# A change to a kernel

A Trainium2 kernel in raw Bass. Each change is traced through the code before it is run; then its result is given, and at the end why.

## The inputs

From the reference program:

~~~python
D_MODEL = 1024
BATCH = 1
SEQ = 128
DEPTH = 1
DEC_BATCH = 1
DEC_SEQ = 512
PAST_LEN = 128
GRID_W = 64
N_HEADS = 8
QK_DIM = 64
V_DIM = 2 * QK_DIM
QK_COLS = N_HEADS * 2 * QK_DIM
V_COLS = N_HEADS * V_DIM
AXIS_DIM = QK_DIM // 2
ROPE_BASE = 10000.0
CONV_W = D_MODEL
CONV_K = 3
N_GROUPS = 4
EXPERTS_PER_GROUP = 4
N_EXPERTS = N_GROUPS * EXPERTS_PER_GROUP
TOP_K = 2
D_EXPERT = 512
Q_BLOCK = 128
IN_COLS = 3 * CONV_W + 2 * QK_COLS + V_COLS + 2 * D_MODEL
EPS = 1e-6
kernel_name = "hybrid_diffusion_conv_diffattn_hmoe_step"
_drawn_inputs = setup_inputs
def setup_inputs(seed: int = 0) -> dict:
    key = jax.random.key(seed)
    ks = jax.random.split(key, 32)
    f32 = jnp.float32
    def nrm(k, shape, scale=1.0):
        return jax.random.normal(k, shape, f32) * scale
    d = D_MODEL
    return {
        "x_prompt": nrm(ks[0], (BATCH, SEQ, d)),
        "x_sample": nrm(ks[1], (DEC_BATCH, DEC_SEQ, d)),
        "cache_k": nrm(ks[2], (DEC_BATCH, DEPTH, PAST_LEN, N_HEADS, 2, QK_DIM)),
        "cache_v": nrm(ks[3], (DEC_BATCH, DEPTH, PAST_LEN, N_HEADS, V_DIM)),
        "c": nrm(ks[4], (DEC_BATCH, d)),
        "c_ctx": nrm(ks[5], (d,)),
        "w_ada": nrm(ks[6], (DEPTH, d, 6 * d), d ** -0.5),
        "b_ada": nrm(ks[7], (DEPTH, 6 * d), 0.02),
        "norm1_g": 1.0 + nrm(ks[8], (DEPTH, d), 0.02),
        "w_in": nrm(ks[9], (DEPTH, d, IN_COLS), d ** -0.5),
        "conv_w": nrm(ks[10], (DEPTH, CONV_K, CONV_W), CONV_K ** -0.5),
        "w_conv_out": nrm(ks[11], (DEPTH, CONV_W, d), CONV_W ** -0.5),
        "q_norm_g": 1.0 + nrm(ks[12], (DEPTH, QK_DIM), 0.02),
        "k_norm_g": 1.0 + nrm(ks[13], (DEPTH, QK_DIM), 0.02),
        "lambda_q1": nrm(ks[14], (DEPTH, QK_DIM), 0.1),
        "lambda_k1": nrm(ks[15], (DEPTH, QK_DIM), 0.1),
        "lambda_q2": nrm(ks[16], (DEPTH, QK_DIM), 0.1),
        "lambda_k2": nrm(ks[17], (DEPTH, QK_DIM), 0.1),
        "subln_g": 1.0 + nrm(ks[18], (DEPTH, V_DIM), 0.02),
        "w_attn_out": nrm(ks[19], (DEPTH, V_COLS, d), V_COLS ** -0.5),
        "w_o": nrm(ks[20], (DEPTH, d, d), d ** -0.5),
        "norm2_g": 1.0 + nrm(ks[21], (DEPTH, d), 0.02),
        "w_grp": nrm(ks[22], (DEPTH, d, N_GROUPS), d ** -0.5),
        "b_grp": nrm(ks[23], (DEPTH, N_GROUPS), 0.01),
        "w_exp": nrm(ks[24], (DEPTH, d, N_EXPERTS), d ** -0.5),
        "b_exp": nrm(ks[25], (DEPTH, N_EXPERTS), 0.01),
        "w1": nrm(ks[26], (DEPTH, N_EXPERTS, d, D_EXPERT), d ** -0.5),
        "w3": nrm(ks[27], (DEPTH, N_EXPERTS, d, D_EXPERT), d ** -0.5),
        "w2": nrm(ks[28], (DEPTH, N_EXPERTS, D_EXPERT, d), D_EXPERT ** -0.5),
    }
def setup_inputs(seed=0):
    import zlib
    import numpy as np
    out = dict(_drawn_inputs(seed))
    spreads = {}
    factors = {'q_norm_g': 6.288,
     'k_norm_g': 2.826,
     'lambda_q1': 8.0,
     'lambda_q2': 4.457,
     'lambda_k2': 3.253,
     'subln_g': 13.319,
     'b_grp': 15.51,
     'b_exp': 14.283,
     'cache_k': 8.0,
     'cache_v': 8.0,
     'norm2_g': 3.943}
    for name, (base, spread) in spreads.items():
        noise = np.random.default_rng([zlib.crc32(name.encode()), seed]).standard_normal(out[name].shape)
        drawn = base * np.exp(spread * noise) if base else spread * noise
        out[name] = __import__('jax').numpy.asarray(drawn.astype(out[name].dtype))
    for name, factor in factors.items():
        out[name] = (out[name] * factor).astype(out[name].dtype)
    return out
~~~

## The kernel

This version passes the check below. Parts that the changes do not touch are left out, as marked.

~~~python
import math
from contextlib import ExitStack
import numpy as np
import concourse.bass as bass
from concourse import mybir
P = 128
D = 1024
N_LAT = 512
N_CTX = 128
T = N_LAT + N_CTX
NT = T // P
CTX = NT - 1
KT = D // P
HEADS = 8
QK = 64
# ... lines 16 to 20 left out
EXPERTS = 16
EGROUPS = 4
FF = 512
SLOTS = 128
SLOT_BITS = 7
CHUNKS = T // SLOTS
CH = 4096
PAIR_ROWS = 1024
PAIRS_ALL = 2 * PAIR_ROWS
W_SLOTS = 4
# ... lines 31 to 41 left out
ROWS = sum(n for _, n in ROW.values())
# ... lines 43 to 86 left out
    last = NT - 1
# ... lines 88 to 99 left out
XG = 4
def last_use(name):
    kind, n = name
# ... lines 103 to 106 left out
    if kind in ("conv", "attn"):
        return INDEX[({"conv": "cv", "attn": "at"}[kind], 4 * n + 3)]
    what, part = divmod(n, 2)
# ... lines 110 to 114 left out
def build(nc, io):
    f32, i32, u32 = mybir.dt.float32, mybir.dt.int32, mybir.dt.uint32
    ALU, ACT, AX = mybir.AluOpType, mybir.ActivationFunctionType, mybir.AxisListType.X
    mult, add, sub = ALU.mult, ALU.add, ALU.subtract
    with ExitStack() as ctx:
        def sb(name, cols, dt=f32, rows=P):
            return ctx.enter_context(nc.sbuf_tensor(name, [rows, cols], dt))
        def sem(name):
            return ctx.enter_context(nc.semaphore(name))
        ring = sb("weight_ring", W_SLOTS * CH)
        x_sb = sb("x", NT * D)
        cols = sb("cols", COLS)
        rows = sb("rows", ROWS)
        mod = sb("mod", 96)
        rwts = sb("router_weights", KT * 20)
        ident = sb("ident", P)
        ones = sb("ones", P)
        tri = sb("tri", P)
        silu_c = sb("silu_c", 16)
# ... lines 134 to 140 stand in the diff
        ropeS = sb("ropeS", 2 * 4 * 64)
        eps = sb("eps", 1)
        neglam = sb("neglam", 8)
        qkstat = sb("qkstat", 2 * 16)
        sm = sb("softmax_stats", 4 * 8)
        ostat = sb("ostat", 2 * NT * HEADS)
# ... lines 147 to 153 stand in the diff
        meta = sb("expert_counts", 48, i32)
        arena = sb("arena", 10240 + 17408)
        Z = 10240
        def at(off, n, rows_=P):
            return arena[0:rows_, off:off + n]
        hT = at(0, KT * T).rearrange("p (k t) -> p k t", k=KT)
        o_tok = at(5120, NT * D).rearrange("p (i n) -> p i n", i=NT)
        qT = at(Z, 2560).rearrange("p (h t) -> p h t", h=GROUP_HEADS)
        kT = at(Z + 2560, 3072).rearrange("p (h t) -> p h t", h=GROUP_HEADS)
        v_sb = at(Z + 5632, 3072).rearrange("p (i n) -> p i n", i=NT + 1)
        prob = [at(Z + 8704 + 1280 * b, 1280).rearrange("p (c k) -> p c k", c=2) for b in range(2)]
        amix = [at(Z + 11264 + 640 * b, 640) for b in range(2)]
        aT = [at(Z + 12544 + 640 * b, 640) for b in range(2)]
        qk_n = [at(Z + 13824 + 512 * b, 512) for b in range(2)]
        qk_s = [at(Z + 14848 + 512 * b, 512) for b in range(2)]
        qk_r = [at(Z + 15872 + 512 * b, 512) for b in range(2)]
# ... lines 170 to 175 stand in the diff
        PADW = T + 4
        t_cc = [at(Z + 10240 + 640 * b, 640) for b in range(2)]
        t_m = [at(Z + 11520 + PADW * b, PADW) for b in range(2)]
        t_cv = [at(Z + 12808 + 642 * b, 642) for b in range(2)]
        gate1 = at(Z + 10240, 2048).rearrange("p (v n) -> p v n", v=2)
        t_gc = at(Z + 14336, 640)
        t_ga = at(Z + 14976, 640)
        t_at = at(Z + 15616, 640)
        t_wo = at(Z + 16256, 512)
        mod2 = at(0, 4096).rearrange("p (s v n) -> p s v n", s=2, v=2)
        h2 = at(Z + 5120, NT * D).rearrange("p (i n) -> p i n", i=NT)
# ... lines 187 to 192 left out
        e_less, e_exp = at(Z + 15392, NT), at(Z + 15397, NT)
        sums = at(Z + 15402, 2 * NT)
        logitT = [at(Z + 15424 + P * b, P, 20) for b in range(2)]
        counts, over, scan, scan2 = at(Z + 15680, 16), at(Z + 15696, 16), at(Z + 15712, 32), at(Z + 15744, 32)
        down = [at(5120, CH), at(Z + 10240, CH)]
        slot_hot = [at(4096 + 512 * b, 2 * SLOTS).rearrange("p (j s) -> p j s", j=2) for b in range(2)]
        pair_hot = [at(4352 + 512 * b, 2 * EXPERTS * CHUNKS).rearrange("p (j e) -> p j e", j=2) for b in range(2)]
        xg = [at(1024 * b, 1024) for b in range(XG)]
        xgT = at(4096, 1024).rearrange("p (k s) -> p k s", k=KT)
# ... lines 202 to 212 stand in the diff
        def col(name):
# ... lines 214 to 220 stand in the diff
            return w[:, 512 * n:512 * (n + 1)].rearrange("(k p) n -> p k n", p=P)
        def up_src(w, e):
            return w[e].rearrange("(k p) n -> p k n", p=P)
        def down_src(e):
            return io["w2"][e].rearrange("(k p) n -> p k n", p=P)
        s_cols, s_rows, s_rope, s_rwts = sem("cols_loaded"), sem("rows_loaded"), sem("rope_loaded"), sem("router_loaded")
        s_x = sem("x_loaded")
        s_kc = [sem(f"cached_k_loaded{g}") for g in range(GROUPS)]
        s_vc = [sem(f"cached_v_loaded{g}") for g in range(GROUPS)]
        s_w = [sem(f"weights_loaded{s}") for s in range(W_SLOTS)]
        s_job = sem("psum_job_done")
        s_emptied = {"dve": sem("emptied_by_dve"), "act": sem("emptied_by_act")}
        s_pool, s_dve, s_act = sem("pool_steps"), sem("dve_steps"), sem("act_steps")
        s_const = sem("constants_made")
        s_silu, s_siluc = sem("silu_act"), sem("silu_c_made")
        s_mod1 = sem("mod1_ready")
        s_xss, s_xsd, s_xrs, s_xn = sem("x_squares"), sem("x_sqrt"), sem("x_rstd"), sem("xn_ready")
        s_lamx, s_lame = sem("lam_sums"), sem("lam_exp")
        s_ropek = sem("rope_tables")
        s_sq, s_ss, s_sd, s_zn, s_m1, s_zr = (sem(n) for n in ("qk_squares", "qk_sums", "qk_sqrt", "qk_normed", "qk_cos_part", "qk_roped"))
        s_nk, s_nv = sem("new_k_stored"), sem("new_v_stored")
        s_tail = sem("first_scores_tail")
        s_scores, s_max, s_exp, s_mix = sem("scores"), sem("maxes"), sem("exps"), sem("mixed_probs")
        s_aTp, s_aT, s_pv, s_o = sem("probs_transposed"), sem("probsT_copied"), sem("pv_done"), sem("o_copied")
        s_oss, s_osd, s_on = sem("o_squares"), sem("o_sqrt"), sem("o_normed")
        s_rowpack, s_rowsT, s_rowsout = sem("rowpack_ready"), sem("rowsT_copied"), sem("rows_stored")
        s_g1rows, s_m2rows, s_g2rows = sem("gate1_rows"), sem("mod2_rows"), sem("gate2_rows")
        s_uT, s_ccp = sem("conv_ready"), sem("cc_ready")
        s_gc, s_ga, s_mixT = sem("gate_conv"), sem("gate_attn"), sem("merged")
        s_x2 = sem("x2_ready")
        s_x2ss, s_x2sum, s_x2sd, s_h2, s_h2out = sem("x2_squares"), sem("x2_sums"), sem("x2_sqrt"), sem("h2_ready"), sem("h2_stored")
        s_rpart = sem("router_bias_parts")
        s_rexp_in, s_rexp, s_mask, s_hot = sem("route_exp_in"), sem("route_exp"), sem("masks_ready"), sem("one_hots_ready")
        s_ramp, s_table, s_pairs, s_meta = sem("ramp_made"), sem("table_summed"), sem("slot_pairs_ready"), sem("meta_ready")
        s_slot = sem("slot_tokens_ready")
# ... lines 256 to 268 stand in the diff
            eng.wait_ge(s_emptied[who], count)
        def job_done(eng, kind, n):
            eng.wait_ge(s_job, INDEX[(kind, n)] + 1)
        def job_psum(kind, n):
            return pair[INDEX[(kind, n)] % PAIRS]
        def more_chunks(eng, body):
            eng.wait_ge(s_meta, 1)
            total = eng.value_load(meta[0:1, 32:33], min_val=0, max_val=EXPERTS * CHUNKS)
# ... lines 277 to 284 left out
        def _(sp):
            sp.dma_start(cols[:, :], io["cols"]).then_inc(s_cols, 16)
            sp.dma_start(rows[:, :], io["rows"].to_broadcast([P, ROWS])).then_inc(s_rows, 16)
# ... lines 288 to 292 left out
            sp.dma_start(x_sb[:, 0:4 * D].rearrange("p (i n) -> p i n", i=4), io["x_sample"].rearrange("(i p) n -> p i n", p=P)).then_inc(s_x, 16)
            sp.dma_start(x_sb[:, 4 * D:], io["x_prompt"]).then_inc(s_x, 16)
            for n in range(1, 4):
                load_chunk(n)
            sp.dma_start(ropet, io["rope"]).then_inc(s_rope, 16)
            sp.dma_start(rwts[:, :], io["w_route"]).then_inc(s_rwts, 16)
# ... lines 299 to 301 left out
            sp.dma_start(rows_dram, rowpackT[:, :]).then_inc(s_rowsout, 16)
            sp.wait_ge(s_rowsout, 16)
# ... lines 304 to 314 left out
                for v in range(2):
                    mod_row(mod2[:, s, v, :], 2 * (s + 1) + v).then_inc(s_m2rows, 16)
            def load_gate_up(e, b):
                for j, w in enumerate((io["w1"], io["w3"])):
                    sp.dma_start(gu_slot[2 * b + j].rearrange("p (k n) -> p k n", k=KT), up_src(w, e)).then_inc(s_wgu[b], 16)
# ... lines 320 to 328 stand in the diff
            load_down(0, 0)
            emptied(sp, INDEX[("wo", 2 * NT - 1)])
            load_down(1, 1)
            sp.wait_ge(s_h2out, 16 * NT)
            for v in range(2):
                mod_row(gate2[:, v, :], 6 + v).then_inc(s_g2rows, 16)
            with sp.Fori(0, (EXPERTS - 2) // 2) as it:
# ... lines 336 to 363 stand in the diff
        def _(pool):
            steps = [0]
            def link(ins):
                steps[0] += 1
                ins.then_inc(s_pool, 1)
                pool.wait_ge(s_pool, steps[0])
            nc.gpsimd.memset(ones[:, :], 1.0).then_inc(s_const, 1)
            link(nc.gpsimd.memset(ident[:, :], 0.0))
            nc.gpsimd.affine_select(out=ident[:, :], in_=ident[:, :], compare_op=ALU.not_equal, fill=1.0, base=0,
                                    pattern=[[-1, P]], channel_multiplier=1).then_inc(s_const, 1)
# ... lines 374 to 379 stand in the diff
                which, i = divmod(zz, NT)
                b = z % 2
                if zz == 0:
                    if g:
                        emptied(pool, INDEX[("kcT", g - 1)])
                        pool.wait_ge(s_pv, 20 * g)
                    pool.dma_start(kc, io["cache_k"][:, GW * g:GW * (g + 1)]).then_inc(s_kc[g], 16)
                    pool.dma_start(v_sb[:, 4, :], io["cache_v"][:, GW * g:GW * (g + 1)]).then_inc(s_vc[g], 16)
# ... lines 388 to 392 left out
                if i == CTX:
# ... lines 394 to 396 left out
                    if which == 1:
                        pool.wait_ge(s_zr, z + 1)
                        pool.dma_start(io["new_k"][:, GW * g:GW * (g + 1)], qk_r[b]).then_inc(s_nk, 16)
                    continue
                src = qk_n[b].rearrange("p (s x a f) -> p s x a f", s=8, x=2, a=2)
                dst = qk_r[b].rearrange("p (s x a f) -> p s x a f", s=8, x=2, a=2)
                sin = ropeS[:, 256 * which + 64 * i:256 * which + 64 * (i + 1)].rearrange("p (x a f) -> p x a f", x=2, a=2)
                nc.gpsimd.tensor_tensor(dst[:, :, :, 0, :], src[:, :, :, 1, :], sin[:, :, 0, :].unsqueeze(1).to_broadcast([P, 8, 2, 16]), mult)
                link(nc.gpsimd.tensor_tensor(dst[:, :, :, 1, :], src[:, :, :, 0, :], sin[:, :, 1, :].unsqueeze(1).to_broadcast([P, 8, 2, 16]), mult))
                pool.wait_ge(s_m1, z + 1 - (z // 5))
# ... lines 407 to 441 stand in the diff
        def _(act):
            A = nc.scalar.activation
            def evict(kind, n, out, in_, func=ACT.Copy):
                job_done(act, kind, n)
                return A(out, in_, func).then_inc(s_emptied["act"], 1)
# ... lines 447 to 451 left out
            A(silu_c[:, :], col("cT"), ACT.Silu).then_inc(s_siluc, 1)
            act.wait_ge(s_x, 32)
            for i in range(NT):
                A(xn[:, i, :], x_sb[:, D * i:D * (i + 1)], ACT.Square, accum_out=stat[:, i:i + 1]).then_inc(s_xss, 1)
            act.wait_ge(s_xss, NT)
            act.wait_ge(s_const, 4)
            A(stat[:, NT:2 * NT], stat[:, 0:NT], ACT.Sqrt, bias=eps[:, :], scale=1.0 / D).then_inc(s_xsd, 1)
            act.wait_ge(s_xrs, 1)
            for i in range(NT):
                A(xn[:, i, :], x_sb[:, D * i:D * (i + 1)], ACT.Copy, scale=stat[:, 2 * NT + i:2 * NT + i + 1]).then_inc(s_xn, 1)
# ... lines 462 to 471 left out
            A(neglam[:, 2:4], neglam[:, 0:2], ACT.Exp).then_inc(s_lame, 1)
            def qk_stats(z):
# ... lines 474 to 477 left out
                A(qk_s[b], job_psum("qk", z)[:, 0:512], ACT.Square).then_inc(s_sq, 1)
                act.wait_ge(s_ss, z + 1)
                A(qkstat[:, 16 * b + 8:16 * b + 16], qkstat[:, 16 * b:16 * b + 8], ACT.Sqrt, bias=eps[:, :], scale=1.0 / QK).then_inc(s_sd, 1)
            def qkT_copy(z):
# ... lines 482 to 484 left out
                if which == 0:
                    dst = qT[:, :, P * i:P * (i + 1)]
                else:
                    off = P * i if i < CTX else KEYS
                    dst = kT[:, :, off:off + P]
                evict("qkT", z, dst, src)
            for g in range(GROUPS):
# ... lines 492 to 508 left out
                act.dma_start(io["new_v"][:, GW * g:GW * (g + 1)], v_sb[:, 5, :]).then_inc(s_nv, 16)
                def probs_T(n):
# ... lines 511 to 515 left out
                    A(aT[n % 2][:, 0:w], psum[:, 3072:3072 + w], ACT.Copy).then_inc(s_aT, 1)
# ... lines 517 to 533 left out
            evict("rowsT", 0, rowpackT[:, :], job_psum("rowsT", 0)[0:64, 0:P])
            act.wait_ge(s_emptied["act"], EMPTIED[INDEX[("rowsT", 0)]][1])
            act.sem_inc(s_rowsT, 1)
            act.wait_ge(s_oss, 1)
            A(ostat[:, 40:80], ostat[:, 0:40], ACT.Sqrt, bias=eps[:, :], scale=1.0 / P).then_inc(s_osd, 1)
            for n in range(KT):
                if n >= 2:
# ... lines 541 to 546 stand in the diff
                A(oT[:, 4 * half:4 * half + 4, P * i:P * (i + 1)], job_psum("oT", j)[:, 0:512].rearrange("p (h t) -> p h t", h=4),
                  ACT.Copy, scale=rowpack[:, 0:1]).then_inc(s_emptied["act"], 1)
            for n in range(KT):
                if n >= 1:
                    emptied(act, INDEX[("cv", n - 1)])
                evict("gc", n, t_gc, job_psum("gc", n)[:, 0:T], ACT.Sigmoid)
                if n >= 1:
                    emptied(act, INDEX[("at", n - 1)])
                evict("ga", n, t_ga, job_psum("ga", n)[:, 0:T], ACT.Sigmoid)
            for j in range(2 * NT):
                i, half = divmod(j, 2)
                act.wait_ge(s_x2, j + 1)
                A(h2[:, i, 512 * half:512 * (half + 1)], x_sb[:, D * i + 512 * half:D * i + 512 * (half + 1)], ACT.Square,
                  accum_out=stat[:, j:j + 1]).then_inc(s_x2ss, 1)
                evict("x2T", j, x2T[:, i, 4 * half:4 * half + 4, :], job_psum("x2T", j)[:, 0:512].rearrange("p (k t) -> p k t", k=4))
                if half:
                    act.wait_ge(s_x2sum, i + 1)
                    A(stat[:, 3 * NT + i:3 * NT + i + 1], stat[:, 2 * NT + i:2 * NT + i + 1], ACT.Sqrt, bias=eps[:, :],
                      scale=1.0 / D).then_inc(s_x2sd, 1)
                    evict("logitT", i, logitT[i % 2], job_psum("logitT", i)[0:20, 0:P])
            act.wait_ge(s_h2, NT)
            act.dma_start(h2_dram[P * CTX:P * NT, :], h2[:, CTX, :]).then_inc(s_h2out, 16)
# ... lines 569 to 574 stand in the diff
            def gate(k):
                act.wait_ge(s_gu, k + 1)
                A(sg, psum[:, 1024:1536], ACT.Silu).then_inc(s_sg, 1)
# ... lines 578 to 615 stand in the diff
            V = nc.vector
            steps = [0]
            def link(ins):
                steps[0] += 1
                ins.then_inc(s_dve, 1)
                dve.wait_ge(s_dve, steps[0])
            V.memset(eps[:, :], EPS).then_inc(s_const, 1)
            dve.wait_ge(s_xsd, 1)
            V.reciprocal(stat[:, 2 * NT:3 * NT], stat[:, NT:2 * NT]).then_inc(s_xrs, 1)
            def ada_copy(n):
                job_done(dve, "adaT", n)
                V.tensor_tensor(mod[:, 8 * n:8 * n + 8].rearrange("p (n v) -> p n v", v=2),
                                job_psum("adaT", n)[:, 0:8].rearrange("p (n v) -> p n v", v=2),
                                col("b_ada")[:, 4 * n:4 * n + 4].unsqueeze(2).to_broadcast([P, 4, 2]), add).then_inc(s_emptied["dve"], 1)
# ... lines 630 to 632 left out
            V.scalar_tensor_tensor(out=a1[:, :].rearrange("p (k v) -> p k v", v=2), in0=mod[:, 16:32].rearrange("p (k v) -> p k v", v=2),
                                   scalar=1.0, in1=col("g1").unsqueeze(2).to_broadcast([P, KT, 2]), op0=add, op1=mult).then_inc(s_mod1, 1)
# ... lines 635 to 644 left out
            V.reduce_sum(neglam[:, 0:2], qk_s[0][:, 0:128].rearrange("p (a n) -> p a n", a=2), axis=AX).then_inc(s_lamx, 1)
# ... lines 646 to 662 left out
            def qk_norm(z):
# ... lines 664 to 668 left out
                V.reduce_sum(ss, qk_s[b].rearrange("p (s d) -> p s d", d=QK), axis=AX).then_inc(s_ss, 1)
# ... lines 670 to 683 left out
            for g in range(GROUPS):
# ... lines 685 to 693 left out
                def mix(n):
# ... lines 695 to 702 left out
                    V.scalar_tensor_tensor(out=amix[n % 2][:, 0:w], in0=prob[n % 2][:, 1, 0:w], scalar=st[:, 2:3],
                                           in1=prob[n % 2][:, 0, 0:w], op0=mult, op1=add).then_inc(s_mix, 1)
                for m in range(items + 3):
# ... lines 706 to 708 left out
                    if m < items:
# ... lines 710 to 715 left out
                        V.reduce_max(st[:, 0:2], S2, axis=AX, negate=True).then_inc(s_max, 1)
# ... lines 717 to 734 left out
            V.tensor_tensor(r_bias.rearrange("p (v n) -> p v n", v=2), job_psum("rbias", 0)[:, 0:40].rearrange("p (v n) -> p v n", v=2),
                            row("b_route").unsqueeze(1).to_broadcast([P, 2, 20]), add).then_inc(s_emptied["dve"], 1)
# ... lines 737 to 760 left out
            for n in range(KT):
# ... lines 762 to 766 left out
                V.tensor_tensor(t_m[b][:, N_LAT + 3:T + 3], ps[:, N_LAT:T], t_cc[b][:, N_LAT:T], mult).then_inc(s_emptied["dve"], 1)
# ... lines 768 to 774 left out
                V.tensor_tensor(uT[:, n, N_LAT:T], ps[:, N_LAT:T], t_cv[b][:, N_LAT + 2:T + 2], mult).then_inc(s_emptied["dve"], 1)
            for n in range(KT):
                emptied(dve, INDEX[("gc", n)])
                job_done(dve, "cv", n)
                V.tensor_tensor(mixT[:, n, :], job_psum("cv", n)[:, 0:T], t_gc, mult).then_inc(s_emptied["dve"], 1)
# ... lines 780 to 783 left out
                V.tensor_tensor(t_at, job_psum("at", n)[:, 0:T], t_ga, mult).then_inc(s_emptied["dve"], 1)
                emptied(dve, INDEX[("at", n)])
                V.tensor_tensor(mixT[:, n, :], mixT[:, n, :], t_at, add).then_inc(s_mixT, 1)
# ... lines 787 to 791 left out
            def residual(j):
                i, n = divmod(j, 2)
                if j:
                    dve.wait_ge(s_x2, j)
# ... lines 796 to 799 left out
                xs = x_sb[:, D * i + 512 * n:D * i + 512 * (n + 1)]
                V.tensor_tensor(xs, xs, t_wo, add).then_inc(s_x2, 1)
            def rstd(i):
                return stat[:, 4 * NT + i:4 * NT + i + 1]
            def x2_rstd(i):
                dve.wait_ge(s_x2ss, 2 * i + 2)
                V.tensor_tensor(stat[:, 2 * NT + i:2 * NT + i + 1], stat[:, 2 * i:2 * i + 1], stat[:, 2 * i + 1:2 * i + 2],
                                add).then_inc(s_x2sum, 1)
# ... lines 808 to 813 left out
            def h2_shifted(i):
                V.tensor_tensor(h2[:, i, :], h2[:, i, :], mod2[:, 1, int(i == CTX), :], add).then_inc(s_h2, 1)
# ... lines 816 to 825 left out
            def choose(i):
# ... lines 827 to 832 left out
                V.scalar_tensor_tensor(out=logit, in0=job_psum("route", i)[:, 0:20], scalar=rstd(i), in1=r_bias[:, 20 * v:20 * (v + 1)],
                                       op0=mult, op1=add).then_inc(s_emptied["dve"], 1)
# ... lines 835 to 848 left out
                V.tensor_tensor(tile_both(i), tile_masks(i)[:, 0, :], tile_masks(i)[:, 1, :], add).then_inc(s_mask, 1)
# ... lines 850 to 892 left out
            h2_scaled(NT - 1)
            choose(NT - 1)
            h2_shifted(NT - 1)
            places(NT - 1)
            dve.wait_ge(s_table, NT)
# ... lines 898 to 909 stand in the diff
            link(V.tensor_scalar(over, counts, float(SLOTS), None, ALU.is_gt))
            for c in range(2, CHUNKS):
                link(V.scalar_tensor_tensor(out=over, in0=counts, scalar=float(SLOTS * c), in1=over, op0=ALU.is_gt, op1=add))
            V.memset(scan, 0.0)
            link(V.memset(scan2, 0.0))
            link(V.tensor_copy(scan[:, 16:32], over))
            a, b_ = scan, scan2
            for d in (1, 2, 4, 8):
                link(V.tensor_tensor(b_[:, 16:32], a[:, 16:32], a[:, 16 - d:32 - d], add))
                a, b_ = b_, a
# ... lines 920 to 961 stand in the diff
            def open_job(kind, n):
                j = INDEX[(kind, n)]
                if j >= PAIRS:
                    emptied(pe, j - PAIRS)
                return pair[j % PAIRS]
# ... lines 967 to 970 left out
            pe.wait_ge(s_const, 4)
# ... lines 972 to 1078 left out
            mm(ps[:, 0:40], ones[:, :], r_part, start=True, stop=True).then_inc(s_job, 1)
# ... lines 1080 to 1089 left out
            for j in range(2 * NT):
                i, half = divmod(j, 2)
# ... lines 1092 to 1110 left out
            def x2_T(j):
                i, half = divmod(j, 2)
                ps = open_job("x2T", j)
                pe.wait_ge(s_x2, j + 1)
# ... lines 1115 to 1165 left out
            mm(ps[:, 0:16], ones[:, :], rt[NT - 1][:, 48:64], start=True, stop=True).then_inc(s_job, 1)
            emptied(pe, INDEX[("count", 0)])
            def tokens_T(k, gathered, value, b):
                pe.wait_ge(gathered, value)
                for t in range(KT):
                    last = tr(psum[:, P * t:P * (t + 1)], xg[b][:, P * t:P * (t + 1)], ident[:, :])
                last.then_inc(s_T, 1)
            def gate_up(k, loaded, value, b):
                pe.wait_ge(s_xgT, k + 1)
                pe.wait_ge(loaded, value)
                for j in range(2):
                    w = gu_slot[2 * b + j].rearrange("p (k n) -> p k n", k=KT)
                    for t in range(KT):
                        last = mm(psum[:, 1024 + 512 * j:1536 + 512 * j], xgT[:, t, :], w[:, t, :], start=(t == 0), stop=(t == KT - 1))
                last.then_inc(s_gu, 1)
            def hidden_T(k):
                pe.wait_ge(s_hh, k + 1)
                for t in range(4):
                    last = tr(psum[:, 2048 + P * t:2048 + P * (t + 1)], hh[:, P * t:P * (t + 1)], ident[:, :])
                last.then_inc(s_HT, 1)
# ... lines 1186 to 1193 stand in the diff
                for half in range(2):
# ... lines 1195 to 1201 stand in the diff
            hidden_T(0)
            gate_up(1, s_wgu[1], 32, 1)
            tokens_T(2, s_xg[2], 16, 2)
            down_proj(0, s_wd[0], 16, 0, first=True)
            hidden_T(1)
            gate_up(2, s_wgu[0], 64, 0)
            tokens_T(3, s_xg[3], 16, 3)
            down_proj(1, s_wd[1], 16, 1)
            hidden_T(2)
            with pe.Fori(0, 3) as it:
                for j in range(4):
                    e, b = 4 * it + 3 + j, (1 + j) % 2
                    gate_up(e, s_wgu[b], it * 64 + 32 * ((3 + j) // 2 + 1), b)
                    tokens_T(e + 1, s_xg[j], it * 16 + 32, j)
                    down_proj(e - 1, s_wd[1 - b], it * 32 + 16 * ((2 + j) // 2 + 1), 1 - b)
                    hidden_T(e)
            gate_up(15, s_wgu[1], 32 * 8, 1)
            down_proj(14, s_wd[0], 16 * 8, 0)
# ... lines 1220 to 1226 stand in the diff
            more_chunks(pe, more)
def rope_tables():
    grid_w, axis = 64, QK // 2
    tok = np.arange(N_LAT)
    pos = np.stack([tok // grid_w, tok % grid_w], axis=1).astype(np.float32)
    inv = (1.0 / (np.float32(10000.0) ** (np.arange(0, axis, 2, dtype=np.float32) / np.float32(axis)))).astype(np.float32)
    ang = pos[:, :, None, None] * inv[None, None, None, :]
    cos = np.broadcast_to(np.cos(ang), (N_LAT, 2, 2, 16)).reshape(4, P, 64)
    sin = (np.sin(ang) * np.array([-1.0, 1.0], np.float32)[None, None, :, None]).reshape(4, P, 64)
    return np.ascontiguousarray(np.stack([cos, sin]).transpose(2, 0, 1, 3).reshape(P, 512).astype(np.float32))
def kernel(**inputs):
# ... lines 1238 to 1248 left out
    rows = np.concatenate([x["q_norm_g"][0], x["k_norm_g"][0], x["lambda_q1"][0], x["lambda_k1"][0], x["lambda_q2"][0], x["lambda_k2"][0],
# ... lines 1250 to 1257 left out
    f32, u32 = mybir.dt.float32, mybir.dt.uint32
    io = {name: nc.dram_tensor("in_" + name, a.shape, f32, kind="ExternalInput").ap() for name, a in arrays.items()}
    outs = {"y_prompt": (N_CTX, D), "y_sample": (N_LAT, D), "new_k": (P, D), "new_v": (P, D)}
    for name, shape in outs.items():
        io[name] = nc.dram_tensor(name, shape, f32, kind="ExternalOutput").ap()
    for name, shape, dt in (("rows_scratch", (64, P), f32), ("h2_scratch", (T, D), f32), ("y_scratch", (PAIRS_ALL, D), f32),
                            ("table_scratch", (SLOTS, EXPERTS * CHUNKS), u32)):
        io[name] = nc.dram_tensor(name, shape, dt, kind="Internal").ap()
# ... lines 1266 to 1269 left out
~~~

## The check

Each version is built for the chip and then run in the instruction-level simulator with its race detector on. The run must end, and the outputs must be finite and agree with the reference within bounds. A version can fail by a data race, a semaphore race, a deadlock, NaN or inf, wrong values, a read of memory that it has not written, or a refusal by the build. The simulator fills memory that was never written with NaN and refuses most reads of bytes that still belong to an earlier tile.

## Change 1, to the kernel above

~~~diff
--- before.py
+++ after.py
@@ -134,7 +134,6 @@
         ada_rows = [sb(f"ada_rows{b}", 512, rows=2) for b in range(2)]
         a1 = sb("scale1_g", 16)
         rowpack = sb("rowpack", 64)
-        rowpackT = sb("rowpackT", P, rows=64)
         stat = sb("stat", 5 * NT)
         chunk_of = sb("chunk_of", 2 * NT, u32)
         ropeC = sb("ropeC", 2 * 4 * 64)
@@ -147,7 +146,12 @@
         ramp = sb("ramp", P, u32)
         idx = sb("slot_tokens", EXPERTS * CHUNKS, u32)
         idxp = sb("slot_pairs", EXPERTS * CHUNKS, u32)
-        idxc = sb("slot_now", 2, u32)
+        idx_lat = ramp[:, 0:EXPERTS * CHUNKS]
+        idx_ctx = sb("slot_rows_ctx", EXPERTS * CHUNKS, u32)
+        is_ctx = ropeC[:, 0:EXPERTS * CHUNKS]
+        w_slot = ropeC[:, 128:128 + EXPERTS + 1]
+        ctx_now = ropeC[:, 160:161]
+        idxc = sb("slot_now", 4, u32)
         unused = sb("unused", 3)
         comb = sb("pair_weights", 2 * NT)
         pair_vals = sb("pair_values", 2 * NT)
@@ -170,6 +174,7 @@
         kc = at(Z + 16896, 512)
         ropet = at(Z + 8704, 512)
         xn = at(5120, NT * D).rearrange("p (i n) -> p i n", i=NT)
+        rowpackT = at(Z, P, 64)
         oT = at(Z, KT * T).rearrange("p (k t) -> p k t", k=KT)
         uT = at(Z + 5120, KT * T).rearrange("p (k t) -> p k t", k=KT)
         mixT = at(5120, KT * T).rearrange("p (k t) -> p k t", k=KT)
@@ -202,11 +207,11 @@
         sg = at(Z, 512)
         hh = at(Z + 512, 512)
         hhT = at(Z + 1024, 512).rearrange("p (k s) -> p k s", k=4)
-        ys = [at(Z + 1536 + 1024 * b, 1024) for b in range(2)]
+        acc = [at(Z + 1536 + 1024 * b, 1024) for b in range(2)]
+        gated = at(Z + 7168, 1024)
         gate2 = at(Z + 5120, 2048).rearrange("p (v n) -> p v n", v=2)
         slot = [ring[:, CH * s:CH * (s + 1)] for s in range(W_SLOTS)]
         gu_slot = [slot[2], slot[3], slot[0], slot[1]]
-        yg = [ring[:, 1024 * j:1024 * (j + 1)] for j in range(2 * NT)]
         psum = ctx.enter_context(nc.psum_tensor("psum", [P, 4096], f32))
         pair = [psum[:, 1024 * j:1024 * (j + 1)] for j in range(PAIRS)]
         table_psum = pair[PAIRS - 1][:, 512:512 + EXPERTS * CHUNKS]
@@ -214,7 +219,8 @@
             return cols[:, COL[name][0]:COL[name][0] + COL[name][1]]
         def row(name):
             return rows[:, ROW[name][0]:ROW[name][0] + ROW[name][1]]
-        rows_dram, h2_dram, y_dram = io["rows_scratch"], io["h2_scratch"], io["y_scratch"]
+        rows_dram, h2_dram = io["rows_scratch"], io["h2_scratch"]
+        w_dram = nc.dram_tensor("w_scratch", (PAIRS_ALL, 1), f32, kind="Internal").ap()
         def chunk_src(name):
             kind, n = name
             w = {"ada": io["w_ada"], "in": io["w_in"], "conv": io["w_conv_out"], "attn": io["w_attn_out"], "o": io["w_o"]}[kind]
@@ -256,13 +262,15 @@
         s_xg = [sem(f"tokens_gathered{b}") for b in range(XG)]
         s_T, s_xgT, s_gu, s_sg, s_hh, s_HT, s_hhT, s_d = (sem(n) for n in (
             "xg_transposed", "xgT_copied", "gate_up_done", "silu_done", "hidden_ready", "hidden_transposed", "hiddenT_copied", "down_done"))
-        s_ydve, s_yact = sem("y_left_copied"), sem("y_right_copied")
+        s_gate, s_prod, s_y = sem("slot_gates_ready"), sem("y_gated"), sem("rows_added")
+        s_wfill = sem("pair_weights_filled")
+        s_comb, s_wout, s_rows_of = sem("pair_weights_ready"), sem("pair_weights_stored"), sem("slot_rows_ready")
+        s_ws = [sem(f"slot_weights_gathered{b}") for b in range(XG)]
+        s_acc, s_put = sem("rows_gathered"), sem("rows_put_back")
         s_wgu = [sem(f"gate_up_loaded{b}") for b in range(2)]
         s_wd = [sem(f"down_loaded{b}") for b in range(2)]
-        s_yst = [sem(f"y_stored{b}") for b in range(2)]
-        s_ofx, s_ofw, s_ofy, s_ofst = sem("more_tokens_gathered"), sem("more_weights_loaded"), sem("more_y_stored"), sem("more_y_confirmed")
-        s_yg = [sem(f"y_gathered{i}") for i in range(NT)]
-        s_out, s_outx = sem("out_ready"), sem("out_stored")
+        s_ofx, s_ofw, s_ofy, s_ofst = sem("more_tokens_gathered"), sem("more_weights_loaded"), sem("more_rows_put"), sem("more_rows_confirmed")
+        s_outx = sem("x2_stored")
         block = ctx.enter_context(nc.Block())
         def emptied(eng, j):
             who, count = EMPTIED[j]
@@ -320,9 +328,13 @@
             def load_down(e, b):
                 sp.dma_start(down[b].rearrange("p (k n) -> p k n", k=4), down_src(e)).then_inc(s_wd[b], 16)
             load_gate_up(0, 0)
-            for i in range(NT - 1):
-                sp.wait_ge(s_h2, i + 1)
-                sp.dma_start(h2_dram[P * i:P * (i + 1), :], h2[:, i, :]).then_inc(s_h2out, 16)
+            for i in range(NT):
+                sp.wait_ge(s_x2, 2 * i + 2)
+                dst = io["y_prompt"] if i == CTX else io["y_sample"][P * i:P * (i + 1), :]
+                sp.dma_start(dst, x_sb[:, D * i:D * (i + 1)]).then_inc(s_outx, 16)
+                if i < CTX:
+                    sp.wait_ge(s_h2, i + 1)
+                    sp.dma_start(h2_dram[P * i:P * (i + 1), :], h2[:, i, :]).then_inc(s_h2out, 16)
             job_done(sp, "wo", 2 * NT - 1)
             load_gate_up(1, 1)
             sp.wait_ge(s_xg[0], 16)
@@ -336,28 +348,20 @@
                 for b in range(2):
                     sp.wait_ge(s_gu, 2 * it + b + 1)
                     load_gate_up(2 * it + b + 2, b)
-                    sp.wait_ge(s_d, 2 * it + b + 1)
+                    sp.wait_ge(s_d, 4 * it + 2 * b + 2)
                     load_down(2 * it + b + 2, b)
             def more(e, c, k):
-                sp.wait_ge(s_d, k + EXPERTS)
+                sp.wait_ge(s_d, k * 2 + 2 * EXPERTS)
                 for j, w in enumerate((io["w1"], io["w3"])):
                     sp.dma_start(gu_slot[j].rearrange("p (k n) -> p k n", k=KT), up_src(w, e)).then_inc(s_ofw, 16)
                 sp.dma_start(down[0].rearrange("p (k n) -> p k n", k=4), down_src(e)).then_inc(s_ofw, 16)
             more_chunks(sp, more)
             job = sp.value_load(meta[0:1, 32:33], min_val=0, max_val=EXPERTS * CHUNKS)
-            for b in range(2):
-                sp.wait_ge(s_yst[b], 16 * EXPERTS // 2)
+            sp.wait_ge(s_outx, 16 * NT)
+            sp.wait_ge(s_put, 32 * EXPERTS)
             with sp.If(job > 0):
                 sp.wait_ge(s_ofst, job)
                 sp.sem_inc(s_ofst, 1)
-            for i in range(NT):
-                for j in range(2):
-                    sp.dma_start(yg[2 * i + j], y_dram[PAIR_ROWS * j + P * i:PAIR_ROWS * j + P * (i + 1), :]).then_inc(s_yg[i], 16)
-            for i in range(NT):
-                sp.wait_ge(s_out, i + 1)
-                dst = io["y_prompt"] if i == CTX else io["y_sample"][P * i:P * (i + 1), :]
-                sp.dma_start(dst, x_sb[:, D * i:D * (i + 1)]).then_inc(s_outx, 16)
-            sp.wait_ge(s_outx, 16 * NT)
             sp.wait_ge(s_nk, 16 * GROUPS)
             sp.wait_ge(s_nv, 16 * GROUPS)
         @block.gpsimd
@@ -374,6 +378,8 @@
             link(nc.gpsimd.memset(tri[:, :], 0.0))
             nc.gpsimd.affine_select(out=tri[:, :], in_=tri[:, :], compare_op=ALU.is_ge, fill=1.0, base=0,
                                     pattern=[[-1, P]], channel_multiplier=1).then_inc(s_const, 1)
+            pool.wait_ge(s_const, 1)
+            pool.dma_start(w_dram.rearrange("(p n) o -> p (n o)", p=P), ones[:, 0:PAIRS_ALL // P]).then_inc(s_wfill, 16)
             nc.gpsimd.iota(ramp[:, :], pattern=[[1, P]], base=0, channel_multiplier=0).then_inc(s_ramp, 1)
             for z in range(2 * NT * GROUPS):
                 g, zz = divmod(z, 2 * NT)
@@ -407,35 +413,59 @@
                 nc.gpsimd.tensor_tensor(qk_r[b], qk_r[b], qk_s[b], add).then_inc(s_zr, 1)
             def gather(b, index, signal):
                 nc.gpsimd.indirect_dma_start(xg[b], None, h2_dram, bass.IndirectOffsetOnAxis(ap=index, axis=0)).then_inc(signal, 16)
-            def scatter(b, index, signal):
-                nc.gpsimd.indirect_dma_start(y_dram, bass.IndirectOffsetOnAxis(ap=index, axis=0), ys[b], None,
+            def gather_weight(column, index, signal):
+                nc.gpsimd.indirect_dma_start(w_slot[:, column:column + 1], None, w_dram, bass.IndirectOffsetOnAxis(ap=index, axis=0),
                                              bounds_check=PAIRS_ALL - 1, oob_is_err=False).then_inc(signal, 16)
+            def take_rows(b, lat, ctx_, signal):
+                nc.gpsimd.indirect_dma_start(acc[b], None, io["y_sample"], bass.IndirectOffsetOnAxis(ap=lat, axis=0),
+                                             bounds_check=N_LAT - 1, oob_is_err=False).then_inc(signal, 16)
+                nc.gpsimd.indirect_dma_start(acc[b], None, io["y_prompt"], bass.IndirectOffsetOnAxis(ap=ctx_, axis=0),
+                                             bounds_check=N_CTX - 1, oob_is_err=False).then_inc(signal, 16)
+            def put_rows(b, lat, ctx_, signal):
+                nc.gpsimd.indirect_dma_start(io["y_sample"], bass.IndirectOffsetOnAxis(ap=lat, axis=0), acc[b], None,
+                                             bounds_check=N_LAT - 1, oob_is_err=False).then_inc(signal, 16)
+                nc.gpsimd.indirect_dma_start(io["y_prompt"], bass.IndirectOffsetOnAxis(ap=ctx_, axis=0), acc[b], None,
+                                             bounds_check=N_CTX - 1, oob_is_err=False).then_inc(signal, 16)
             pool.wait_ge(s_slot, 1)
             pool.wait_ge(s_h2out, 16 * NT)
             for e in range(XG):
                 gather(e, idx[:, e * CHUNKS:e * CHUNKS + 1], s_xg[e])
+            pool.wait_ge(s_wout, 32)
+            for e in range(XG):
+                gather_weight(e, idxp[:, e * CHUNKS:e * CHUNKS + 1], s_ws[e])
+            pool.wait_ge(s_rows_of, 1)
+            pool.wait_ge(s_outx, 16 * NT)
             for e in range(EXPERTS):
+                lat, ctx_ = idx_lat[:, e * CHUNKS:e * CHUNKS + 1], idx_ctx[:, e * CHUNKS:e * CHUNKS + 1]
+                if e:
+                    pool.wait_ge(s_put, 32 * e)
+                take_rows(e % 2, lat, ctx_, s_acc)
                 if e + XG < EXPERTS:
                     pool.wait_ge(s_T, e + 1)
                     gather(e % XG, idx[:, (e + XG) * CHUNKS:(e + XG) * CHUNKS + 1], s_xg[e % XG])
-                pool.wait_ge(s_ydve, e + 1)
-                pool.wait_ge(s_yact, e + 1)
-                scatter(e % 2, idxp[:, e * CHUNKS:e * CHUNKS + 1], s_yst[e % 2])
+                pool.wait_ge(s_y, e + 1)
+                put_rows(e % 2, lat, ctx_, s_put)
+                if e + XG < EXPERTS:
+                    gather_weight(e + XG, idxp[:, (e + XG) * CHUNKS:(e + XG) * CHUNKS + 1], s_ws[e % XG])
             copies = steps[0]
             def more(e, c, k):
                 pool.wait_ge(s_T, k + EXPERTS)
-                pool.wait_ge(s_yst[1], 16 * EXPERTS // 2)
-                nc.gpsimd.tensor_copy(idxc[:, 0:1], idx[:, bass.ds(e * CHUNKS + c, 1)])
-                nc.gpsimd.tensor_copy(idxc[:, 1:2], idxp[:, bass.ds(e * CHUNKS + c, 1)]).then_inc(s_pool, 1)
+                pool.wait_ge(s_put, 32 * EXPERTS)
+                now = bass.ds(e * CHUNKS + c, 1)
+                nc.gpsimd.tensor_copy(idxc[:, 0:1], idx[:, now])
+                nc.gpsimd.tensor_copy(idxc[:, 1:2], idxp[:, now])
+                nc.gpsimd.tensor_copy(idxc[:, 2:3], idx_lat[:, now])
+                nc.gpsimd.tensor_copy(idxc[:, 3:4], idx_ctx[:, now])
+                nc.gpsimd.tensor_copy(ctx_now[:, 0:1], is_ctx[:, now]).then_inc(s_pool, 1)
                 pool.wait_ge(s_pool, k + (copies + 1))
                 nc.gpsimd.tensor_tensor(unused[:, 0:1], ones[:, 0:1], ones[:, 0:1], mult)
                 gather(0, idxc[:, 0:1], s_ofx)
-                pool.wait_ge(s_ydve, k + EXPERTS + 1)
+                gather_weight(EXPERTS, idxc[:, 1:2], s_ofx)
+                take_rows(0, idxc[:, 2:3], idxc[:, 3:4], s_ofx)
+                pool.wait_ge(s_y, k + EXPERTS + 1)
                 nc.gpsimd.tensor_tensor(unused[:, 1:2], ones[:, 0:1], ones[:, 0:1], mult)
-                pool.wait_ge(s_yact, k + EXPERTS + 1)
-                nc.gpsimd.tensor_tensor(unused[:, 2:3], ones[:, 0:1], ones[:, 0:1], mult)
-                scatter(0, idxc[:, 1:2], s_ofy)
-                pool.wait_ge(s_ofy, k * 16 + 16)
+                put_rows(0, idxc[:, 2:3], idxc[:, 3:4], s_ofy)
+                pool.wait_ge(s_ofy, k * 32 + 32)
                 pool.sem_inc(s_ofst, 1)
             more_chunks(pool, more)
         @block.scalar
@@ -541,6 +571,7 @@
                     job_done(act, "cb", n - 2)
                     emptied(act, INDEX[("cx", n - 2)])
                 evict("cc", n, t_cc[n % 2], job_psum("cc", n)[:, 0:T])
+            act.wait_ge(s_rowsout, 16)
             for j in range(2 * NT):
                 i, half = divmod(j, 2)
                 job_done(act, "oT", j)
@@ -569,6 +600,11 @@
             act.wait_ge(s_rexp_in, 1)
             A(g_exp, g_less, ACT.Exp)
             A(e_exp, e_less, ACT.Exp).then_inc(s_rexp, 1)
+            act.wait_ge(s_comb, 1)
+            act.wait_ge(s_wfill, 16)
+            for j in range(2):
+                act.dma_start(w_dram[PAIR_ROWS * j:PAIR_ROWS * j + T, :].rearrange("(i p) o -> p (i o)", p=P),
+                              comb[:, NT * j:NT * (j + 1)], allow_slow_non_contiguous=True).then_inc(s_wout, 16)
             def tokens_T(k):
                 act.wait_ge(s_T, k + 1)
                 A(xgT.rearrange("p k s -> p (k s)"), psum[:, 0:1024], ACT.Copy).then_inc(s_xgT, 1)
@@ -578,38 +614,20 @@
             def hidden_T(k):
                 act.wait_ge(s_HT, k + 1)
                 A(hhT.rearrange("p k s -> p (k s)"), psum[:, 2048:2560], ACT.Copy).then_inc(s_hhT, 1)
-            def y_right(k, b):
-                act.wait_ge(s_d, k + 1)
-                A(ys[b][:, 512:1024], psum[:, 3072:3584], ACT.Copy).then_inc(s_yact, 1)
             tokens_T(0)
             gate(0)
             tokens_T(1)
             hidden_T(0)
-            for e in (1, 2):
+            with act.Fori(1, EXPERTS - 1) as e:
                 gate(e)
                 tokens_T(e + 1)
-                y_right(e - 1, (e - 1) % 2)
                 hidden_T(e)
-            with act.Fori(0, 6) as it:
-                for j in range(2):
-                    e = 2 * it + 3 + j
-                    gate(e)
-                    tokens_T(e + 1)
-                    act.wait_ge(s_yst[j], it * 16 + 16)
-                    y_right(e - 1, j)
-                    hidden_T(e)
-            gate(15)
-            act.wait_ge(s_yst[0], 16 * 7)
-            y_right(14, 0)
-            hidden_T(15)
-            act.wait_ge(s_yst[1], 16 * 7)
-            y_right(15, 1)
-            act.wait_ge(s_yst[0], 16 * 8)
+            gate(EXPERTS - 1)
+            hidden_T(EXPERTS - 1)
             def more(e, c, k):
                 tokens_T(k + EXPERTS)
                 gate(k + EXPERTS)
                 hidden_T(k + EXPERTS)
-                y_right(k + EXPERTS, 0)
             more_chunks(act, more)
         @block.vector
         def _(dve):
@@ -898,12 +916,16 @@
             V.tensor_scalar(idxp[:, :], table_psum, float(PAIRS_ALL), None, add).then_inc(s_pairs, 1)
             dve.wait_ge(s_pairs, 1)
             V.tensor_scalar(idx[:, :], idxp[:, :], PAIR_ROWS - 1, None, ALU.bitwise_and).then_inc(s_slot, 1)
+            link(V.tensor_scalar(idx_lat[:, :], idxp[:, :], PAIRS_ALL + PAIR_ROWS - 1, None, ALU.bitwise_and))
+            V.tensor_scalar(idx_ctx[:, :], idx_lat[:, :], N_LAT, None, ALU.bitwise_xor)
+            dve.wait_ge(s_slot, 1)
+            V.tensor_scalar(is_ctx[:, :], idx[:, :], float(N_LAT), None, ALU.is_ge).then_inc(s_rows_of, 1)
             dve.wait_ge(s_rexp, 1)
             gsum, whole = sums[:, 0:NT], sums[:, NT:2 * NT]
             link(V.reduce_sum(gsum, g_exp.rearrange("p (i n) -> p i n", i=NT), axis=AX))
             link(V.scalar_tensor_tensor(out=whole, in0=e_exp, scalar=1.0, in1=gsum, op0=add, op1=mult))
             link(V.reciprocal(comb[:, 0:NT], whole))
-            link(V.tensor_tensor(comb[:, NT:2 * NT], comb[:, 0:NT], e_exp, mult))
+            V.tensor_tensor(comb[:, NT:2 * NT], comb[:, 0:NT], e_exp, mult).then_inc(s_comb, 1)
             job_done(dve, "count", 0)
             V.tensor_copy(counts, job_psum("count", 0)[:, 0:16]).then_inc(s_emptied["dve"], 1)
             emptied(dve, INDEX[("count", 0)])
@@ -920,42 +942,42 @@
             link(V.tensor_copy(meta[:, 0:16], counts))
             link(V.tensor_copy(meta[:, 16:32], a[:, 15:31]))
             V.tensor_copy(meta[:, 32:33], a[:, 31:32]).then_inc(s_meta, 1)
-            def hidden(k):
+            dve.wait_ge(s_g2rows, 32)
+            link(V.tensor_tensor(gate2[:, 1, :], gate2[:, 1, :], gate2[:, 0, :], sub))
+            dve.wait_ge(s_rows_of, 1)
+            def hidden(k, column):
                 dve.wait_ge(s_sg, k + 1)
-                V.tensor_tensor(hh, psum[:, 1536:2048], sg, mult).then_inc(s_hh, 1)
-            def y_left(k, b):
-                dve.wait_ge(s_d, k + 1)
-                V.tensor_copy(ys[b][:, 0:512], psum[:, 2560:3072]).then_inc(s_ydve, 1)
-            hidden(0)
-            for e in (1, 2):
-                hidden(e)
-                y_left(e - 1, (e - 1) % 2)
-            with dve.Fori(0, 6) as it:
-                for j in range(2):
-                    e = 2 * it + 3 + j
-                    hidden(e)
-                    dve.wait_ge(s_yst[j], it * 16 + 16)
-                    y_left(e - 1, j)
-            hidden(15)
-            dve.wait_ge(s_yst[0], 16 * 7)
-            y_left(14, 0)
-            dve.wait_ge(s_yst[1], 16 * 7)
-            y_left(15, 1)
-            dve.wait_ge(s_yst[0], 16 * 8)
+                V.scalar_tensor_tensor(out=hh, in0=psum[:, 1536:2048], scalar=w_slot[:, column:column + 1], in1=sg,
+                                       op0=mult, op1=mult).then_inc(s_hh, 1)
+            def slot_gates(flag):
+                V.scalar_tensor_tensor(out=gated, in0=gate2[:, 1, :], scalar=flag, in1=gate2[:, 0, :], op0=mult,
+                                       op1=add).then_inc(s_gate, 1)
+            def add_rows(k, b):
+                dve.wait_ge(s_gate, k + 1)
+                for half in range(2):
+                    dve.wait_ge(s_d, k * 2 + (half + 1))
+                    part = gated[:, 512 * half:512 * (half + 1)]
+                    V.tensor_tensor(part, psum[:, 2560 + 512 * half:3072 + 512 * half], part, mult).then_inc(s_prod, 1)
+                    dve.wait_ge(s_prod, k * 2 + (half + 1))
+                    rows_ = acc[b][:, 512 * half:512 * (half + 1)]
+                    last = V.tensor_tensor(rows_, rows_, part, add)
+                last.then_inc(s_y, 1)
+            for e in range(EXPERTS):
+                dve.wait_ge(s_ws[e % XG], 16 * (e // XG + 1))
+                hidden(e, e)
+                if e:
+                    dve.wait_ge(s_acc, 32 * e)
+                    add_rows(e - 1, (e - 1) % 2)
+                    dve.wait_ge(s_y, e)
+                slot_gates(is_ctx[:, e * CHUNKS:e * CHUNKS + 1])
+            dve.wait_ge(s_acc, 32 * EXPERTS)
+            add_rows(EXPERTS - 1, (EXPERTS - 1) % 2)
             def more(e, c, k):
-                hidden(k + EXPERTS)
-                y_left(k + EXPERTS, 0)
+                hidden(k + EXPERTS, EXPERTS)
+                dve.wait_ge(s_y, k + EXPERTS)
+                slot_gates(ctx_now[:, 0:1])
+                add_rows(k + EXPERTS, 0)
             more_chunks(dve, more)
-            dve.wait_ge(s_g2rows, 32)
-            for i in range(NT):
-                v = int(i == CTX)
-                dve.wait_ge(s_yg[i], 32)
-                y1, y2 = yg[2 * i], yg[2 * i + 1]
-                link(V.tensor_scalar(y1, y1, comb[:, i:i + 1], None, mult))
-                link(V.scalar_tensor_tensor(out=y1, in0=y2, scalar=comb[:, NT + i:NT + i + 1], in1=y1, op0=mult, op1=add))
-                link(V.tensor_tensor(y1, y1, gate2[:, v, :], mult))
-                xs = x_sb[:, D * i:D * (i + 1)]
-                V.tensor_tensor(xs, xs, y1, add).then_inc(s_out, 1)
         @block.tensor
         def _(pe):
             mm, tr = nc.tensor.matmul, nc.tensor.transpose
@@ -1186,8 +1208,7 @@
             def down_proj(k, loaded, value, b, first=False):
                 pe.wait_ge(s_hhT, k + 1)
                 if not first:
-                    pe.wait_ge(s_ydve, k)
-                    pe.wait_ge(s_yact, k)
+                    pe.wait_ge(s_prod, k * 2)
                 if loaded is not None:
                     pe.wait_ge(loaded, value)
                 w = down[b].rearrange("p (k n) -> p k n", k=4)
@@ -1195,7 +1216,7 @@
                     for t in range(4):
                         last = mm(psum[:, 2560 + 512 * half:3072 + 512 * half], hhT[:, t, :], w[:, t, 512 * half:512 * (half + 1)],
                                   start=(t == 0), stop=(t == 3))
-                last.then_inc(s_d, 1)
+                    last.then_inc(s_d, 1)
             tokens_T(0, s_xg[0], 16, 0)
             gate_up(0, s_wgu[0], 32, 0)
             tokens_T(1, s_xg[1], 16, 1)
@@ -1220,7 +1241,7 @@
             hidden_T(15)
             down_proj(15, s_wd[1], 16 * 8, 1)
             def more(e, c, k):
-                tokens_T(k + EXPERTS, s_ofx, (k + 1) * 16, 0)
+                tokens_T(k + EXPERTS, s_ofx, (k + 1) * 64, 0)
                 gate_up(k + EXPERTS, s_ofw, (k + 1) * 48, 0)
                 hidden_T(k + EXPERTS)
                 down_proj(k + EXPERTS, None, 0, 0)
~~~

### Trace

1. The diff, hunk by hunk.
 - `rowpackT` moves from its own tensor to `at(Z, P, 64)`.
 - `idx_lat` aliases `ramp`; `is_ctx`, `w_slot` and `ctx_now` alias `ropeC` columns 0-79, 128-144 and 160; `idx_ctx` is new and `idxc` grows to 4.
 - `ys` becomes `acc` (Z+1536..3584); `gated` is at Z+7168..8192; `yg` goes. `w_dram` replaces `y_dram`.
 - New semaphores replace the y ones; `s_outx` now counts x2 stores.
 - SP stores x2 into the outputs early; the `s_d` counts double.
 - Pool fills `w_dram` from `ones`, then gathers weights, takes rows and puts rows back.
 - ACT gains a wait on `s_rowsout`, stores `comb`, and loses `y_right`.
 - DVE builds the row indices, scales `hh`, and adds into `acc`.
 - PE increments `s_d` per half and waits on `s_prod`.

2. Does `rowpackT` overwrite live `qT` (Z..Z+2560)? Its writer, `evict("rowsT", 0, ...)`, follows the group loop on ACT, which consumes the scores made from `qT`. Its reader is the SP DMA that increments `s_rowsout`. The next printed writer of Z is `oT` on ACT, behind the new `act.wait_ge(s_rowsout, 16)`. SP lines 299-301, ahead of that DMA, are left out, so whether they could block is not decided here.

3. Index values. `idxp` is 1024*j + token, or 2048 when empty. `& 3071` gives the token, or 2048. `^ 512` takes token 512 to 0, 639 to 127, 0 to 512, and 2048 to 2560. Bounds 511 and 127 therefore keep exactly the latent rows and the context rows. `idx_ctx` reads `idx_lat` behind `link`, and `is_ctx` waits on `s_slot`. The values are right.

4. Aliases. `ramp` serves the DVE's earlier one-hots; the DVE writes `idx_lat` after `s_table`. The rope tables are last needed in attention, and `w_slot` is written only after `s_wout`, which follows `s_comb` from the DVE. An empty slot keeps an old finite table value in `w_slot` and old `oT`-region bytes in `acc`; both put-backs skip that row. No NaN path is visible.

5. Weight path. `comb[:, NT*j+i]` at partition p lands at 1024*j + 128*i + p, which is the pair index. ACT waits on `s_wfill` before storing, so the fill cannot overwrite it. Scaling `hh` by w and multiplying the down projection by `gate2[0] + flag*(gate2[1]-gate2[0])` gives the old sum.

6. Row read-modify-write. For e=0: `take_rows` follows `s_outx` at 80. For e=1 it waits on `s_put` at 32, for e=15 on 480. The DVE waits on `s_acc` at 32*e before `add_rows(e-1)`; take e cannot start until put e-1 has landed, so no surplus increment fills the count. In `more`, the gather, the weight and two takes give 64 per trip, matching `(k + 1) * 64`; puts give 32.

7. Do the two takes into one `acc[b]` race? They are two DMAs in flight with overlapping destination patterns, and the Trainium skill's DMA page says one queue does not order them. The bounds checks leave their rows disjoint, so no byte is written twice if skipped rows are untouched. Whether the detector goes by bytes or by the whole pattern is not shown; some risk stays.

8. `s_d`. SP at it=0, b=0 waits for 2; at it=6, b=1 for 28, when experts 0..13 are done. `more` waits for 32+2k. PE's `down_proj(k)` waits on `s_prod` at 2k, so both halves of k-1 have been read from banks 5 and 6. At k=1 that is 2, at k=15 it is 30.

9. Deadlock? `s_y` at e+1 needs `add_rows(e)`, which follows `hidden(e+1)`. That needs weight gather e+1 (prefetched, or issued at pool trip e-3) and `gate_up(e+1)`, whose tokens came at trip e-3. PE reaches `down_proj(e)` after `tokens_T(e+2)`, gathered at trip e-2. The DVE's early `s_g2rows` wait needs SP past `s_xg[0]`, which needs `s_slot`, already signalled. No cycle among the printed lines.

10. ACT without `y_right`: `gate(e)` rewrites `sg` after `gate_up(e)`, which PE issues after `hidden_T(e-1)`, itself waiting on `s_hh` at e. `hhT` is rewritten after `s_HT`, behind `down_proj(e-1)` on PE. `gated` overlaps `h2`, but `s_g2rows` follows all five h2 stores.

11. The fill reads `ones` after `pool.wait_ge(s_const, 1)`. Who increments `s_const`? Pool does three times: the `ones` memset, the `ident` select and the `tri` select. The DVE does once, in `V.memset(eps[:, :], EPS).then_inc(s_const, 1)`, with nothing ordering it against Pool. The other printed waits on this semaphore ask for 4, the full total. A wait for 1 can be met by the eps memset instead of by `ones`. Two engines' unordered increments can therefore each meet it, and the one-column eps memset is likely to be first.

12. Does something else order the bytes? `link(nc.gpsimd.memset(ident...))` is behind the `ones` memset on the same queue, so the contents are probably safe. That protects the data. A detector that counts increments known to be complete could accept the new wait, since Pool's own have passed.

13. Weighing. Values, counts and row ordering close. Two doubts stay: the paired takes into `acc`, and the wait for 1 on a semaphore incremented by both Pool and the DVE. The second is met first, near the start of the run, on every schedule, and fits a wait that different increments can meet. The forecast is a semaphore race, with a real chance that Pool's own completed increments satisfy the check.

Verdict before the run: it fails with a semaphore race (chance of passing: 42 in 100).

### Result

The version failed with a data race.

~~~text
RaceCondition: Single-core race (core 0)
WRITE(arena) without proper synchronization with prior op WRITE(arena) that updates rows_gathered to 16, but this WRITE only waited on rows_gathered >= 0. Both are SDMA packets (numbered per (queue, engine) ring, over the whole run, in the order their producers registered them): prior is packets on SWDGE queue 0 (qPoolDynamic) engines 0,1,2,3,4,5,6,7,8,9,10,11,12,13,14,15 (#15 on engine 0); current is packets on SWDGE queue 0 (qPoolDynamic) engines 0,1,2,3,4,5,6,7,8,9,10,11,12,13,14,15 (#16 on engine 0): same ring (engine 0), but no packet from #15 up to (not including) #16 carries DMB or WB,  [cut]
Prior Instruction I-479 :  PL DMACopy out=[dt.float32@arena_set+11776:[[27648, 128], [1, 1024]]] in=[dt.float32@y_sample_set:[[1024, 512], [1, 1024]], dt.uint32@ramp_set:[[128, 128], [1, 1]], R[Pool_val_511_477]] queue=qPoolDynamic mode=Copy oob_is_err=False cce_op=AluOpType.bypass single_packet=False ant_dge_precooked=False  update:S[rows_gathered]+=16
Current Instruction I-482 :  PL DMACopy out=[dt.float32@arena_set+11776:[[27648, 128], [1, 1024]]] in=[dt.float32@y_prompt_set:[[1024, 128], [1, 1024]], dt.uint32@slot_rows_ctx_set:[[80, 128], [1, 1]], R[Pool_val_127_480]] queue=qPoolDynamic mode=Copy oob_is_err=False cce_op=AluOpType.bypass single_packet=False ant_dge_precooked=False  update:S[rows_gathered]+=16
~~~

## Why change 1 failed

Another version passed the same check. Against the failing version:

~~~diff
--- before.py
+++ after.py
@@ -416,9 +416,10 @@
             def gather_weight(column, index, signal):
                 nc.gpsimd.indirect_dma_start(w_slot[:, column:column + 1], None, w_dram, bass.IndirectOffsetOnAxis(ap=index, axis=0),
                                              bounds_check=PAIRS_ALL - 1, oob_is_err=False).then_inc(signal, 16)
-            def take_rows(b, lat, ctx_, signal):
+            def take_rows(b, lat, ctx_, signal, landed):
                 nc.gpsimd.indirect_dma_start(acc[b], None, io["y_sample"], bass.IndirectOffsetOnAxis(ap=lat, axis=0),
                                              bounds_check=N_LAT - 1, oob_is_err=False).then_inc(signal, 16)
+                pool.wait_ge(signal, landed)
                 nc.gpsimd.indirect_dma_start(acc[b], None, io["y_prompt"], bass.IndirectOffsetOnAxis(ap=ctx_, axis=0),
                                              bounds_check=N_CTX - 1, oob_is_err=False).then_inc(signal, 16)
             def put_rows(b, lat, ctx_, signal):
@@ -439,7 +440,7 @@
                 lat, ctx_ = idx_lat[:, e * CHUNKS:e * CHUNKS + 1], idx_ctx[:, e * CHUNKS:e * CHUNKS + 1]
                 if e:
                     pool.wait_ge(s_put, 32 * e)
-                take_rows(e % 2, lat, ctx_, s_acc)
+                take_rows(e % 2, lat, ctx_, s_acc, 32 * e + 16)
                 if e + XG < EXPERTS:
                     pool.wait_ge(s_T, e + 1)
                     gather(e % XG, idx[:, (e + XG) * CHUNKS:(e + XG) * CHUNKS + 1], s_xg[e % XG])
@@ -461,7 +462,7 @@
                 nc.gpsimd.tensor_tensor(unused[:, 0:1], ones[:, 0:1], ones[:, 0:1], mult)
                 gather(0, idxc[:, 0:1], s_ofx)
                 gather_weight(EXPERTS, idxc[:, 1:2], s_ofx)
-                take_rows(0, idxc[:, 2:3], idxc[:, 3:4], s_ofx)
+                take_rows(0, idxc[:, 2:3], idxc[:, 3:4], s_ofx, k * 64 + 48)
                 pool.wait_ge(s_y, k + EXPERTS + 1)
                 nc.gpsimd.tensor_tensor(unused[:, 1:2], ones[:, 0:1], ones[:, 0:1], mult)
                 put_rows(0, idxc[:, 2:3], idxc[:, 3:4], s_ofy)
~~~

`take_rows` issues two indirect DMAs, both with destination `acc[b]`: first from `io["y_sample"]`, then from `io["y_prompt"]`. Nothing stands between them. The message names this pair: I-479 and I-482 both write `arena_set+11776`, which is Z+1536 = 10240+1536, so `acc[0]`. Each covers 128 rows of 1024 floats. I-479 raises `rows_gathered` to 16, while I-482 "only waited on rows_gathered >= 0". They are neighbours on one ring, #15 and #16, with no barrier.

The deciding rule is on the DMA page, and the message applies it: sharing a ring does not order two DMAs' writes, while a wait on the first one's full completion increment does. The detector took the destination as the whole pattern, without regard to which rows the bounds check drops.

The repair puts `pool.wait_ge(signal, landed)` between the two. Its values fit: 32*e + 16 in the expert loop, and k*64 + 48 in `more`, where the gather, the weight and the first take make 48. That orders the writes truly.

On a chip, harm is not settled. By the index arithmetic a slot is latent, context or empty, so no row is in range for both DMAs. If skipped rows are left unwritten, no byte is written twice. Not run.

The trace in hindsight. Step 7 found the place, "Do the two takes into one `acc[b]` race?", and quoted the right rule, then let the disjoint rows weigh against it. The printed destination is the whole of `acc[b]` in both calls, and the indices are run-time data; the unwaited pair was visible before the run.

Step 11 raised the doubt that the forecast took up, and it was not the fault. The run got past the fill with no complaint about `s_const`, and the passing version's diff leaves that wait alone. Its fear for `ones` was already met by step 12: the awaited `ident` memset follows the `ones` memset on Pool, and partition k belongs to the same core in both.

Step 13 chose wrongly: it put that doubt first because the wait is met early "on every schedule", although step 12 had found the bytes probably safe and the wait perhaps acceptable. That a wait comes early does not make it a race. Step 6 is right about totals (32 per expert, 64 per extra trip), but a total awaited by the DVE, or by PE in the extra trips, orders neither take against the other.

To carry over. When a change sends two indirect DMAs to one SBUF tile with complementary bounds checks, look for a completion wait between them: disjoint run-time rows did not satisfy this detector, and sharing a queue does not order their writes.
